# A change to a kernel

A Trainium2 kernel in raw Bass. Each change is traced through the code before it is run; then its result is given, and at the end why.

## The inputs

From the reference program:

~~~python
D_MODEL = 1024
BATCH = 1
SEQ = 256
DEPTH = 2
HEAD_DIM = 64
MIX_WIDTH = D_MODEL
DIFF_WIDTH = MIX_WIDTH // 2
DIFF_HEADS = DIFF_WIDTH // (2 * HEAD_DIM)
SWA_WIDTH = MIX_WIDTH - DIFF_WIDTH
SWA_Q_HEADS = SWA_WIDTH // HEAD_DIM
SWA_KV_HEADS = 2
SWA_GROUP = SWA_Q_HEADS // SWA_KV_HEADS
WINDOW = 128
BLOCK = 128
D_FF = ((8 * D_MODEL // 3 + 127) // 128) * 128
ROPE_THETA = 10000.0
ALPHA = (2.0 * DEPTH) ** 0.25
BETA = (8.0 * DEPTH) ** -0.25
LN_EPS = 1e-5
RMS_EPS = 1e-5
DQ = DIFF_HEADS * 2 * HEAD_DIM
DK = DIFF_HEADS * 2 * HEAD_DIM
DV = DIFF_HEADS * 2 * HEAD_DIM
SQ = SWA_Q_HEADS * HEAD_DIM
SK = SWA_KV_HEADS * HEAD_DIM
SV = SWA_KV_HEADS * HEAD_DIM
IN_COLS = DQ + DK + DV + SQ + SK + SV
CHUNK = 64
D_A = D_MODEL // 2
S5_H = 16
S5_G = D_A // S5_H
S5_P = 64
DT_MIN = 1e-3
DT_MAX = 1e-1
D_B = D_MODEL - D_A
POOL_WINDOWS = (2, 4, 8, 16)
POOL_GROUPS = len(POOL_WINDOWS)
POOL_C = D_B // POOL_GROUPS
SB_HEADS = 16
SB_HEAD_DIM = D_MODEL // SB_HEADS
TOP_K = 2
def setup_inputs(seed=0):
    out = dict(first_inputs(seed))
    for name, value in second_inputs(seed + 1).items():
        if name != "x":
            out[name + "_2"] = value
    return out
def setup_inputs(seed=0):
    import zlib
    import numpy as np
    out = dict(_drawn_inputs(seed))
    spreads = {}
    factors = {'swa_sink': 8.0,
     's5_lambda_re_2': 8.0,
     's5_b_im_2': 2.894,
     's5_c_re_2': 2.69,
     's5_c_im_2': 3.368,
     'ln_ffn_g_2': 3.963}
    for name, (base, spread) in spreads.items():
        noise = np.random.default_rng([zlib.crc32(name.encode()), seed]).standard_normal(out[name].shape)
        drawn = base * np.exp(spread * noise) if base else spread * noise
        out[name] = jnp.asarray(drawn.astype(out[name].dtype))
    for name, factor in factors.items():
        out[name] = (out[name] * factor).astype(out[name].dtype)
    return out
~~~

## The kernel

This version passes the check below. Parts that the changes do not touch are left out, as marked.

~~~python
import math
from contextlib import ExitStack, contextmanager
import numpy as np
import concourse.bass as bass
from concourse import mybir
ALU = mybir.AluOpType
ACT = mybir.ActivationFunctionType
F32 = mybir.dt.float32
F32R = mybir.dt.float32r
I32 = mybir.dt.int32
AX_X = mybir.AxisListType.X
P = 128
T = 256
TT = T // P
D = 1024
KD = D // P
DEPTH = 2
D_FF = ((8 * D // 3 + 127) // 128) * 128
HALF = 256
FF_STEPS = D_FF // HALF
UNIT = 2048
RAW = 6
# ... lines 23 to 27 left out
HD = 64
# ... lines 29 to 32 left out
WINDOW = 128
N_EXPERTS = 16
D_EXPERT = 512
# ... lines 36 to 45 stand in the diff
TP_HI = 6.28125
TP_MID = float(np.float32(TWO_PI - TP_HI) * 1.0)
# ... lines 48 to 53 stand in the diff
        self.engine, self.n, self.term = engine, {}, {}
    def __call__(self, sem, k=1):
        self.n[id(sem)] = self.n.get(id(sem), 0) + k
# ... lines 57 to 62 stand in the diff
        before = dict(self.n)
        with self.engine.Fori(0, rounds) as i:
            self.term = {id(s): i * k for s, k in per_round}
            yield i
        for s, k in per_round:
            assert self.n.get(id(s), 0) - start[id(s)] == k, (s, k, self.n.get(id(s), 0) - start[id(s)])
            self.n[id(s)] = start[id(s)] + rounds * k
        for key, n in self.n.items():
            assert key in start or n == before.get(key), "a semaphore waited for, but not named"
        self.term = {}
# ... lines 73 to 75 left out
        self.rounds = (steps - 1 - peeled) // 2
        assert peeled + 1 + 2 * self.rounds == steps
class FeedForward(Gated):
# ... lines 79 to 81 left out
        self.experts = False
    def gate_up(self, i, j, u):
        at = 2 * i + j
        if isinstance(at, int):
            return self.gate_v[u, at], self.up_v[u, at]
        return (self.gate_v[u, bass.ds(at, 1)].rearrange("o p k c -> (o p) k c"),
                self.up_v[u, bass.ds(at, 1)].rearrange("o p k c -> (o p) k c"))
    def down(self, i, j):
        at = 2 * i + j
# ... lines 91 to 95 left out
        ins = [w.rearrange("e (u k p) (j c) -> u j e p k c", p=P, u=2, c=HALF) for w in (w1, w3)]
        super().__init__(*ins, w2.rearrange("e (j k p) c -> j e p k c", p=P, k=2), MOE_STEPS, 1)
        self.experts = True
    def pick(self, v, i, j):
        e, half = i + j // EXPERT_STEPS, j % EXPERT_STEPS
# ... lines 101 to 103 left out
    def gate_up(self, i, j, u):
        return self.pick(self.gate_v[u], i, j), self.pick(self.up_v[u], i, j)
    def down(self, i, j):
        return self.pick(self.down_v, i, j)
def program(nc, a, out):
    with ExitStack() as ctx:
        def sb(name, shape, dt=F32):
            return ctx.enter_context(nc.sbuf_tensor(name, shape, dt))
        def bank(name):
            return ctx.enter_context(nc.psum_tensor(name, [P, 512], F32))
        def sem(name):
            return ctx.enter_context(nc.semaphore(name))
# ... lines 116 to 121 left out
        gate_act = sb("gate_act", [P, TT, HALF])
        h = sb("h", [P, TT, HALF])
        ht_hi = sb("ht_hi", [P, 2, T], F32R)
        ht_lo = sb("ht_lo", [P, 2, T], F32R)
        ln_gb = sb("ln_gb", [P, 2, D])
        ident = sb("ident", [P, P])
# ... lines 128 to 133 left out
        swa_mask = sb("swa_mask", [P, TT, T])
        causal = sb("causal", [P, T])
        gates = sb("gates", [P, TT, N_EXPERTS])
        small = sb("small", [P, 384])
        params = sb("params", [P, 984])
        pool_w = sb("pool_w", [P, 4, P])
        rw_hi = sb("rw_hi", [P, KD, N_EXPERTS], F32R)
        rw_lo = sb("rw_lo", [P, KD, N_EXPERTS], F32R)
# ... lines 142 to 148 stand in the diff
        unit_loaded = [sem(f"unit_loaded{i}") for i in range(RAW)]
        hi_ready = sem("hi_ready")
        lo_ready = sem("lo_ready")
        unit_used = sem("unit_used")
        const_loaded = sem("const_loaded")
        const_made = sem("const_made")
        gb_loaded = sem("gb_loaded")
        x_loaded = sem("x_loaded")
        first_half = sem("first_half")
        y_half = sem("y_half")
        gate_ready = sem("gate_ready")
        h_ready = sem("h_ready")
        h_turned = sem("h_turned")
        ht_hi_ready = sem("ht_hi_ready")
        ht_lo_ready = sem("ht_lo_ready")
# ... lines 164 to 170 left out
        dve_link = sem("dve_link")
# ... lines 172 to 212 left out
        rw_lo_ready = sem("rw_lo_ready")
        routed = sem("routed")
        route_sig = sem("route_sig")
# ... lines 216 to 221 stand in the diff
        moe = [Experts(a["moe_w1_2"][l], a["moe_w3_2"][l], a["moe_w2_2"][l]) for l in range(DEPTH)]
        def by_rows(w, rows, c0, c1):
            return w[rows[0] * P:rows[1] * P, c0:c1].rearrange("(k p) c -> p k c", p=P)
        @block.sync
        def _(sp):
            seen = Tally(sp)
            n = [0]
            def load(*pieces):
                s = n[0] % RAW
                if n[0] >= RAW:
                    sp.wait_ge(lo_ready, seen(lo_ready))
                k = pieces[0].shape[1]
                dst = raw[s][:, :].rearrange("p (k c) -> p k c", k=k)
                c = UNIT // k // len(pieces)
                for q, src in enumerate(pieces):
                    sp.dma_start(dst[:, :, q * c:(q + 1) * c], src).then_inc(unit_loaded[s], 32 // len(pieces))
                n[0] += 1
            def load_gated(w):
                def step(i, j):
                    load(*w.gate_up(i, j, 0))
                    load(*w.gate_up(i, j, 1))
                    if not isinstance(i, int) or j > 0:
                        load(w.down(i, j - 1))
# ... lines 245 to 280 left out
        def carve(tensor, at, *dims):
            n = int(np.prod(dims))
            v = tensor[:, at:at + n]
            if len(dims) == 1:
                return v
            names = "abcd"[:len(dims)]
            return v.rearrange(f"p ({' '.join(names)}) -> p {' '.join(names)}",
                               **{k: d for k, d in zip(names[1:], dims[1:])})
        freq, time_row = cst[:, C_FREQ:C_FREQ + 32], cst[:, C_TIME:C_TIME + T]
# ... lines 290 to 340 left out
        sink_e = carve(small, 16, 2, 2)
        inv = carve(small, 20, 2, 2)
        nmax = carve(small, 24, 2, 2)
        ssq = carve(small, 28, TT, DIFF_HEADS)
        srs = carve(small, 36, TT, DIFF_HEADS)
        neg_sink = carve(small, 44, DEPTH, SWA_Q)
# ... lines 347 to 360 stand in the diff
            def link(ins):
                ins.then_inc(pool_link, 1)
                pool.wait_ge(pool_link, seen(pool_link))
            def load(dst, src, to=const_loaded):
                pool.dma_start(dst, src, allow_slow_non_contiguous=True).then_inc(to, 16)
# ... lines 366 to 369 left out
            pool.memset(ident[:, :], 0.0).then_inc(pool_link, 1)
            pool.wait_ge(pool_link, seen(pool_link))
            pool.affine_select(out=ident[:, :], in_=ident[:, :], compare_op=ALU.not_equal, fill=1.0, base=0,
                               pattern=[[-1, P]], channel_multiplier=1).then_inc(const_made, 1)
# ... lines 374 to 395 left out
            pool.affine_select(out=swa_mask[:, 0, :], in_=swa_mask[:, 0, :], compare_op=ALU.is_ge, fill=FAR,
                               base=WINDOW, pattern=[[-1, T]], channel_multiplier=1).then_inc(const_made, 1)
            pool.affine_select(out=swa_mask[:, 1, :], in_=swa_mask[:, 1, :], compare_op=ALU.is_ge, fill=FAR,
                               base=WINDOW - P, pattern=[[1, T]], channel_multiplier=-1).then_inc(const_made, 1)
            pool.affine_select(out=causal[:, P:T], in_=causal[:, P:T], compare_op=ALU.is_gt, fill=FAR, base=0,
                               pattern=[[-1, P]], channel_multiplier=1).then_inc(const_made, 1)
            pool.affine_select(out=before[:, :, :], in_=before[:, :, :], compare_op=ALU.is_gt, fill=0.0, base=0,
                               pattern=[[1, N_EXPERTS], [-1, N_EXPERTS]], channel_multiplier=0).then_inc(const_made, 1)
            def ln_rstd(eps):
                pool.wait_ge(const_made, 7)
# ... lines 406 to 412 left out
            for l in range(DEPTH):
# ... lines 414 to 416 left out
                link(pool.tensor_scalar(srs, ssq, 1.0 / P, RMS_EPS, ALU.mult, ALU.add))
                pool.tensor_tensor(srs, srs, minus_half[:, 0:1].broadcast_to([P, TT, DIFF_HEADS]), ALU.pow)\
                    .then_inc(sub_rstd, 1)
# ... lines 420 to 425 stand in the diff
                ln_rstd(4 * LN_EPS)
                if l < DEPTH - 1:
# ... lines 428 to 433 left out
            for i in range(S5_TILES):
# ... lines 435 to 444 left out
                pool.tensor_tensor(st5[:, b, 0], n5[:, 0, 0], n5[:, 1, 1], ALU.subtract).then_inc(st_ready, 1)
                pool.tensor_tensor(st5[:, b, 1], n5[:, 0, 1], n5[:, 1, 0], ALU.add).then_inc(st_ready, 1)
# ... lines 447 to 467 left out
        def mm3(pe, dst, left, right, start, stop):
            pe.matmul(dst, left[0], right[0], start=start, stop=False)
            pe.matmul(dst, left[0], right[1], start=False, stop=False)
            return pe.matmul(dst, left[1], right[0], start=False, stop=stop)
        @block.tensor
        def _(pe):
            seen = Tally(pe)
            n = [0]
            def unit(k):
                s = n[0] % SPLIT
                n[0] += 1
                pe.wait_ge(lo_ready, seen(lo_ready))
                return [w[s][:, :].rearrange("p (k c) -> p k c", k=k) for w in (hi, lo)]
            def xt_part(k, t):
                return xt_hi[:, k, t * P:(t + 1) * P], xt_lo[:, k, t * P:(t + 1) * P]
            def tile(banks, parts=2, half=None):
                for u in range(parts):
                    w = unit(KD // parts)
                    width = UNIT // (KD // parts)
                    for t in range(TT):
                        for k in range(KD // parts):
                            mm = mm3(pe, banks[t][:, 0:width], xt_part(u * (KD // parts) + k, t), (w[0][:, k], w[1][:, k]),
                                     u == 0 and k == 0, u == parts - 1 and k == KD // parts - 1)
                        if t == 0 and u == parts - 1 and half is not None:
                            mm.then_inc(half, 1)
                    mm.then_inc(unit_used, 1)
# ... lines 494 to 496 left out
            def turn_h(p=False):
                if p:
                    pe.wait_ge(p_loaded, seen(p_loaded, 16))
                else:
                    pe.wait_ge(h_ready, seen(h_ready, TT))
                for k in range(2):
                    for t in range(TT):
                        mm = pe.transpose(turn_bank[0][:, k * T + t * P:k * T + (t + 1) * P], h[:, t, k * P:(k + 1) * P],
                                          ident[:, :])
                mm.then_inc(h_turned, 1)
            def down(first, last):
                w = unit(2)
                pe.wait_ge(ht_lo_ready, seen(ht_lo_ready))
                for t in range(TT):
                    for c in range(2):
                        for k in range(2):
                            left = ht_hi[:, k, t * P:(t + 1) * P], ht_lo[:, k, t * P:(t + 1) * P]
                            right = [v[:, k, c * 512:(c + 1) * 512] for v in w]
                            mm = mm3(pe, y_bank[t][c][:, :], left, right, first and k == 0, last and k == 1)
                    if t == 0 and last:
                        mm.then_inc(y_half, 1)
                mm.then_inc(unit_used, 1)
            def gated(w):
                def step(j):
                    tile(h_bank, half=first_half)
                    if j > 0:
                        down(j == 1, False)
                    turn_h()
                for j in range(w.peeled + 1):
                    step(j)
                with seen.loop(w.rounds, [(lo_ready, 6), (h_ready, 2 * TT), (ht_lo_ready, 2)]):
                    step(w.peeled + 1)
                    step(w.peeled + 2)
                n[0] += 6 * (w.rounds - 1)
                down(False, True)
            def turn_to_xt(src, ready, also=None):
                for t in range(TT):
# ... lines 534 to 537 left out
                    for b in range(2):
                        if t > 0:
                            pe.wait_ge(xt_lo_ready, seen(xt_lo_ready))
                        for k in range(4):
                            mm = pe.transpose(turn_bank[b][:, k * P:(k + 1) * P],
                                              src[:, t, (4 * b + k) * P:(4 * b + k + 1) * P], ident[:, :])
                        mm.then_inc(x_turned, 1)
# ... lines 545 to 643 left out
            def s5_and_pool():
# ... lines 645 to 681 left out
                for g in range(4):
                    pe.wait_ge(pooled, seen(pooled))
                    mm = pe.matmul(turn_bank[g // 2][:, (g % 2) * T:(g % 2 + 1) * T], pool_w[:, g, :],
                                   pool_pad[(g + 1) % 2][:, g, 16:], start=True, stop=True)
                mm.then_inc(pool_mixed, 1)
                w = unit(4)
                pe.wait_ge(xt_lo_ready, seen(xt_lo_ready))
                for m in range(4):
                    for k in range(4):
                        mm = mm3(pe, h_bank[m // 2][:, (m % 2) * T:(m % 2 + 1) * T],
                                 [v[:, k, m * P:(m + 1) * P] for v in w], (xt_hi[:, k, :], xt_lo[:, k, :]), k == 0, k == 3)
                mm.then_inc(unit_used, 1)
                pe.wait_ge(xt_lo_ready, seen(xt_lo_ready, 2))
                matrix()
            def before_experts():
                pe.wait_ge(rw_lo_ready, 1)
                for t in range(TT):
                    for k in range(KD):
                        mm = mm3(pe, h_bank[t][:, 0:N_EXPERTS], xt_part(k, t), (rw_hi[:, k, :], rw_lo[:, k, :]),
                                 k == 0, k == KD - 1)
# ... lines 702 to 712 stand in the diff
            for l in range(DEPTH):
                gated(ff[l][0])
                turn_to_xt(x, x_ready)
                hybrid(l)
                turn_to_xt(x, x_ready)
                gated(ff[l][1])
                turn_to_xt(x, x_ready)
            for l in range(DEPTH):
# ... lines 721 to 727 stand in the diff
        def _(act):
            seen = Tally(act)
            n = [0]
            def link(ins):
                ins.then_inc(act_link, 1)
                act.wait_ge(act_link, seen(act_link))
            def split(times=1):
                for _ in range(times):
                    s, r = n[0] % SPLIT, n[0] % RAW
                    act.wait_ge(unit_loaded[r], seen(unit_loaded[r], 32))
                    if n[0] >= SPLIT:
                        act.wait_ge(unit_used, seen(unit_used))
                    act.activation(hi[s][:, :], raw[r][:, :], ACT.Copy).then_inc(hi_ready, 1)
                    n[0] += 1
            def wait_units():
                act.wait_ge(unit_used, n[0] - AHEAD)
            def gated(w):
                def silu(t):
                    act.activation(gate_act[:, t], h_bank[t][:, 0:HALF], ACT.Silu).then_inc(gate_ready, 1)
                def step(j):
                    split(1 if j == 0 else 2)
                    act.wait_ge(first_half, seen(first_half))
                    silu(0)
                    act.wait_ge(unit_used, seen.ahead(unit_used, 2 if j == 0 else 1))
                    silu(1)
                    split()
                    act.wait_ge(h_turned, seen(h_turned))
                    act.activation(ht_hi[:, :, :].rearrange("p k t -> p (k t)"), turn_bank[0][:, :], ACT.Copy)\
                        .then_inc(ht_hi_ready, 1)
                for j in range(w.peeled + 1):
                    step(j)
                with seen.loop(w.rounds, [(s, 32) for s in unit_loaded] + [(unit_used, 6), (first_half, 2), (h_turned, 2)]):
                    step(1)
                    step(1)
                n[0] += 6 * (w.rounds - 1)
                if w is not moe[-1]:
                    split()
            def turned_to_xt():
# ... lines 766 to 771 left out
            def turned_rows(dsts):
                for r, dst in enumerate(dsts):
                    act.wait_ge(row_turned, seen(row_turned))
                    src = turn_bank[r % 2][:, :].rearrange("p (m t) -> p m t", m=2)
# ... lines 776 to 858 left out
            def s5_and_pool():
# ... lines 860 to 888 left out
                act.activation(xt_hi[:, 0:4, :], y5, ACT.Copy).then_inc(xt_hi_ready, 1)
# ... lines 890 to 895 left out
                act.activation(xt_hi[:, 0:4, :], y5, ACT.Copy).then_inc(xt_hi_ready, 1)
# ... lines 897 to 901 left out
                split(4)
            def before_experts(l):
                if l == 0:
                    act.activation(rw_hi[:, :, :], router_w, ACT.Copy).then_inc(rw_hi_ready, 1)
# ... lines 906 to 911 stand in the diff
                    for t in range(TT):
                        act.activation(ple_gate[:, t, j * 512:(j + 1) * 512], y_bank[t][j][:, :], ACT.Sigmoid)\
                            .then_inc(ple_sig, 1)
                act.wait_ge(h_turned, seen(h_turned))
# ... lines 916 to 921 stand in the diff
            act.wait_ge(const_made, 7)
            act.wait_ge(lam_sums, 1)
            act.activation(lam_e, lam_e, ACT.Exp).then_inc(lam_exps, 1)
            make_rope()
            for l in range(DEPTH):
                gated(ff[l][0])
# ... lines 928 to 930 left out
                gated(ff[l][1])
                turned_to_xt()
            for l in range(DEPTH):
# ... lines 934 to 940 stand in the diff
        def _(dve):
            seen = Tally(dve)
            n = [0]
            def link(ins):
                ins.then_inc(dve_link, 1)
                dve.wait_ge(dve_link, seen(dve_link))
            def split(times=1):
                for _ in range(times):
                    s, r = n[0] % SPLIT, n[0] % RAW
                    dve.wait_ge(hi_ready, seen(hi_ready))
                    dve.tensor_tensor(lo[s][:, :], raw[r][:, :], hi[s][:, :].bitcast(F32), ALU.subtract)\
                        .then_inc(lo_ready, 1)
                    n[0] += 1
            def wait_units():
                dve.wait_ge(unit_used, n[0] - AHEAD)
            def low_h():
                dve.wait_ge(ht_hi_ready, seen(ht_hi_ready))
                dve.tensor_tensor(ht_lo[:, :, :].rearrange("p k t -> p (k t)"), turn_bank[0][:, :],
                                  ht_hi[:, :, :].bitcast(F32).rearrange("p k t -> p (k t)"), ALU.subtract)\
                    .then_inc(ht_lo_ready, 1)
            def gated(w):
                def step(i, j):
                    split(1 if j == 0 else 2)
                    for t in range(TT):
                        dve.wait_ge(gate_ready, seen(gate_ready))
                        up = h_bank[t][:, HALF:2 * HALF]
                        if w.experts:
                            e = i + j // EXPERT_STEPS
                            g = gates[:, t, e:e + 1] if isinstance(e, int) else gates[:, t, bass.ds(e, 1)]
                            ins = dve.scalar_tensor_tensor(out=h[:, t], in0=up, scalar=g, in1=gate_act[:, t],
                                                           op0=ALU.mult, op1=ALU.mult)
                        else:
                            ins = dve.tensor_tensor(h[:, t], up, gate_act[:, t], ALU.mult)
                        ins.then_inc(h_ready, 1)
                    split()
                    low_h()
                for j in range(w.peeled + 1):
                    step(0, j)
                with seen.loop(w.rounds, [(hi_ready, 6), (gate_ready, 2 * TT), (ht_hi_ready, 2)]) as i:
                    step(i, w.peeled + 1)
                    step(i, w.peeled + 2)
                n[0] += 6 * (w.rounds - 1)
                if w is not moe[-1]:
                    split()
# ... lines 985 to 1166 left out
            def s5_and_pool():
# ... lines 1168 to 1248 left out
                dve.tensor_tensor(xt_lo[:, 0:4, :], y5, xt_hi[:, 0:4, :].bitcast(F32), ALU.subtract).then_inc(xt_lo_ready, 1)
# ... lines 1250 to 1253 left out
                dve.tensor_tensor(xt_lo[:, 0:4, :], y5, xt_hi[:, 0:4, :].bitcast(F32), ALU.subtract).then_inc(xt_lo_ready, 1)
                dve.wait_ge(xt_hi_ready, seen(xt_hi_ready))
                for g in range(4):
                    ins = dve.scalar_tensor_tensor(out=xt_lo[:, 4 + g, :], in0=turn_bank[g // 2][:, (g % 2) * T:(g % 2 + 1) * T],
                                                   scalar=pool_scale[:, g:g + 1], in1=xt_hi[:, 4 + g, :].bitcast(F32),
                                                   op0=ALU.mult, op1=ALU.subtract)
                ins.then_inc(xt_lo_ready, 1)
                split(4)
            def before_experts(l):
                if l == 0:
                    dve.wait_ge(rw_hi_ready, 1)
# ... lines 1265 to 1270 stand in the diff
                four = r_sel.rearrange("p t (g e) -> p (t g) e", g=N_GROUPS)
                for i, (u, v, op) in enumerate(((0, 1, ALU.max), (0, 1, ALU.min), (2, 3, ALU.max), (2, 3, ALU.min))):
                    dve.tensor_tensor(r_two[:, i], four[:, :, u], four[:, :, v], op).then_inc(dve_link, 1)
                dve.wait_ge(dve_link, seen(dve_link, 4))
                dve.tensor_tensor(r_two[:, 4], r_two[:, 0], r_two[:, 2], ALU.max).then_inc(dve_link, 1)
                dve.tensor_tensor(r_two[:, 5], r_two[:, 0], r_two[:, 2], ALU.min).then_inc(dve_link, 1)
                dve.tensor_tensor(r_two[:, 6], r_two[:, 1], r_two[:, 3], ALU.max).then_inc(dve_link, 1)
                dve.wait_ge(dve_link, seen(dve_link, 3))
# ... lines 1279 to 1281 left out
                def rank(values, t, n_values, dst):
# ... lines 1283 to 1285 left out
                    dve.tensor_tensor(g, others, mine, ALU.is_gt).then_inc(dve_link, 1)
                    dve.tensor_tensor(q, others, mine, ALU.is_equal).then_inc(dve_link, 1)
                    dve.wait_ge(dve_link, seen(dve_link, 2))
# ... lines 1289 to 1291 left out
                for t in range(TT):
                    rank(score[:, t], t, N_GROUPS, r_grp[:, t])
                    link(dve.tensor_scalar(r_grp[:, t], r_grp[:, t], 0.5, FAR, ALU.is_gt, ALU.mult))
                    away = r_grp[:, t].rearrange("p (g o) -> p g o", o=1).broadcast_to([P, N_GROUPS, 4])
                    link(dve.tensor_tensor(r_sel[:, t].rearrange("p (g e) -> p g e", g=N_GROUPS),
# ... lines 1297 to 1312 stand in the diff
                    else:
                        wait_units()
                    for c in range(2):
                        at = slice(c * 512, (c + 1) * 512)
                        ins = dve.tensor_tensor(ple_gate[:, t, at], y_bank[t][c][:, :], ple_gate[:, t, at], ALU.mult)
                        if c == 0:
                            link(ins)
                    ins.then_inc(tile_taken, 1)
# ... lines 1321 to 1326 stand in the diff
            for l in range(DEPTH):
                gated(ff[l][0])
# ... lines 1329 to 1333 left out
                gated(ff[l][1])
                norm(3 * l + 2, 2 * ALPHA, x_ready)
                low_xt()
            for l in range(DEPTH):
                (s5_and_pool, stick_breaking)[l]()
# ... lines 1339 to 1345 stand in the diff
                else:
                    norm(7 + 2 * l, 1.0, x_final, split_ahead=1)
# ... lines 1348 to 1377 left out
~~~

## The check

Each version is built for the chip and then run in the instruction-level simulator with its race detector on. The run must end, and the outputs must be finite and agree with the reference within bounds. A version can fail by a data race, a semaphore race, a deadlock, NaN or inf, wrong values, a read of memory that it has not written, or a refusal by the build. The simulator fills memory that was never written with NaN and refuses most reads of bytes that still belong to an earlier tile. The race detector takes semaphore waits and drains, with what follows from them, as order. Queue order serves between TensorE's matmuls and transposes, except in the row-tile case below; on another engine it does not order a compute instruction's write after an earlier compute instruction's read, whatever the distance. It also counts as data races, when nothing orders them, two engines on one PSUM bank and 32-partition quadrant, reads included; two matmuls from different row tiles of one tiling mode into one bank and quadrant; and two Pool instructions in which different Q7 cores both read or both write the same 16 partitions, the cores being counted from each operand's start partition. A wait on an engine's compute instruction covers its earlier compute instructions. Most reads of SBUF or PSUM bytes last written under another tensor's name are refused, padding included.

## Change 1, to the kernel above

~~~diff
--- before.py
+++ after.py
@@ -36,10 +36,13 @@
 EXPERT_STEPS = D_EXPERT // HALF
 MOE_STEPS = N_EXPERTS * EXPERT_STEPS
 N_GROUPS = 4
+SLOT_ROUNDS = (N_EXPERTS - 4) // 2
 PLE = 256
 G5, P5, H5 = 32, 64, 16
 S5_TILES = G5 * P5 // P
 POOL_WINDOWS = (2, 4, 8, 16)
+SLOTS = P
+ELSEWHERE = 4096.0
 TWO_PI = 2.0 * math.pi
 PI_IN = 3.1415925
 ROUND = 1.5 * 2.0 ** 23
@@ -48,6 +51,7 @@
 TP_MID = math.floor((TWO_PI - TP_HI) * 2.0 ** 21) / 2.0 ** 21
 TP_LO = TWO_PI - TP_HI - TP_MID
 GELU_C = 2.0 * math.sqrt(2.0 / math.pi)
+WORK_AT = 171968
 C_FREQ, C_TIME, C_COUNT, C_PAR, C_END = 0, 32, 288, 352, 354
 class Tally:
     def __init__(self, engine):
@@ -57,6 +61,10 @@
         return self.n[id(sem)] + self.term.get(id(sem), 0)
     def ahead(self, sem, k):
         return self.n.get(id(sem), 0) + k + self.term.get(id(sem), 0)
+    def save(self):
+        return dict(self.n)
+    def restore(self, saved):
+        self.n = dict(saved)
     @contextmanager
     def loop(self, rounds, per_round):
         start = {id(s): self.n.get(id(s), 0) for s, _ in per_round}
@@ -142,7 +150,9 @@
         before = sb("before", [P, N_EXPERTS, N_EXPERTS])
         half_pi = sb("half_pi", [P, 1])
         position = sb("position", [P, TT], I32)
-        work = sb("work", [P, 14336])
+        work = nc.alloc_sbuf_tensor_at("work", [P, 14336], F32, offset=WORK_AT)
+        slot_mem = nc.alloc_sbuf_tensor_at("slot_mem", [P, 11744], F32R, offset=WORK_AT)
+        overflow = sb("overflow", [P, 1], I32)
         y_bank = [[bank(f"y{t}{c}") for c in range(2)] for t in range(TT)]
         h_bank = [bank(f"h{t}") for t in range(TT)]
         turn_bank = [bank(f"turn{t}") for t in range(TT)]
@@ -216,6 +226,17 @@
         gates_ready = sem("gates_ready")
         p_loaded = sem("p_loaded")
         ple_sig = sem("ple_sig")
+        placed = sem("placed")
+        overflow_known = sem("overflow_known")
+        x_high = sem("x_high")
+        slots_ready = [sem(f"slots_ready{l}") for l in range(DEPTH)]
+        gathered = [sem(f"gathered{l}") for l in range(DEPTH)]
+        xe_ready = [sem(f"xe_ready{l}") for l in range(DEPTH)]
+        first_gates = [sem(f"first_gates{l}") for l in range(DEPTH)]
+        turn_taken = [sem(f"turn_taken{l}") for l in range(DEPTH)]
+        last_out = [sem(f"last_out{l}") for l in range(DEPTH)]
+        ye_hi_ready = [sem(f"ye_hi_ready{l}") for l in range(DEPTH)]
+        ye_lo_ready = [sem(f"ye_lo_ready{l}") for l in range(DEPTH)]
         block = ctx.enter_context(nc.Block())
         ff = [[FeedForward(a["ffn1_w_in"][l], a["ffn1_w_out"][l]), FeedForward(a["ffn2_w_in"][l], a["ffn2_w_out"][l])]
               for l in range(DEPTH)]
@@ -347,14 +368,28 @@
         s5v = [carve(small, 64 + 16 * i, 16) for i in range(20)]
         (dt5, ang5, mag5, k5, r5, sin5, cos5, phi5, abs5, lbr, lbi, den, fre, fim, tmpa, tmpb) = s5v[:16]
         ple_gate = carve(work, 0, TT, D)
-        r_s = carve(work, 4096, TT, N_EXPERTS)
-        r_sel = carve(work, 4128, TT, N_EXPERTS)
-        r_two = carve(work, 4160, 8, TT * N_GROUPS)
-        r_grp = carve(work, 4224, TT, N_GROUPS)
-        r_rank = carve(work, 4232, TT, N_EXPERTS)
-        r_sum = carve(work, 4264, TT)
-        r_gt = carve(work, 4352, N_EXPERTS, N_EXPERTS)
-        r_eq = carve(work, 4608, N_EXPERTS, N_EXPERTS)
+        r_s = carve(work, 11776, TT, N_EXPERTS)
+        r_sel = carve(work, 11808, TT, N_EXPERTS)
+        r_two = carve(work, 11840, 8, TT * N_GROUPS)
+        r_grp = carve(work, 11904, TT, N_GROUPS)
+        r_rank = carve(work, 11912, TT, N_EXPERTS)
+        r_sum = carve(work, 11944, TT)
+        r_gt = carve(work, 12032, N_EXPERTS, N_EXPERTS)
+        r_eq = carve(work, 12288, N_EXPERTS, N_EXPERTS)
+        ye = carve(slot_mem, 0, 2, D)
+        xr = carve(slot_mem, 2048, 2, TT, D)
+        xe = [carve(slot_mem, 6144 + 2048 * b, 4, 2, 2, SLOTS) for b in range(2)]
+        pick = carve(slot_mem, 10240, 2, TT, SLOTS)
+        pick_t = carve(slot_mem, 10752, 2, T)
+        tri = carve(slot_mem, 11264, 2, P)
+        ident_r = carve(slot_mem, 11520, P)
+        chosen = carve(slot_mem, 11648, TT, N_EXPERTS)
+        gates_r = carve(slot_mem, 11680, 2, TT, N_EXPERTS)
+        tri_ones = swa_mask[:, 0, :]
+        slot_of = carve(small, 64, TT, N_EXPERTS)
+        slot_gate = carve(small, 96, 2)
+        most = carve(small, 98, 1)
+        slot_row = time_row[:, 0:SLOTS]
         @block.gpsimd
         def _(pool):
             seen = Tally(pool)
@@ -420,6 +455,12 @@
                 ln_rstd(LN_EPS)
                 next_ln(a["ln_g"][l, 2], a["ln_b"][l, 2])
                 if l == DEPTH - 1:
+                    link(pool.memset(tri_ones, 1.0))
+                    link(pool.affine_select(out=tri_ones[:, 0:P], in_=tri_ones[:, 0:P], compare_op=ALU.is_ge, fill=0.0,
+                                            base=0, pattern=[[1, P]], channel_multiplier=-1))
+                    pool.affine_select(out=tri_ones[:, 0:P], in_=tri_ones[:, 0:P], compare_op=ALU.not_equal,
+                                       fill=-ELSEWHERE, base=0, pattern=[[-1, P]], channel_multiplier=1)\
+                        .then_inc(const_made, 1)
                     for i, n in enumerate(("re", "im")):
                         load(b_nat[:, i], a[f"s5_b_{n}_2"][0].rearrange("(i g) p h -> (g p) i h", g=2), s5_loaded)
                         load(c_nat[:, i], a[f"s5_c_{n}_2"][0].rearrange("(c g) h p -> (g h) c p", c=4), s5_loaded)
@@ -702,11 +743,121 @@
                     mm.then_inc(routed, 1)
                 for j in range(2):
                     tile([y_bank[t][j] for t in range(TT)])
+                pe.wait_ge(gates_ready, seen(gates_ready))
+                products = ((0, tri[:, 0], 0, True, True), (1, tri[:, 1], 0, True, False), (1, tri[:, 0], 1, False, True),
+                            (2, tri[:, 1], 0, True, False), (2, tri[:, 1], 1, False, True))
+                for at, left, t, start, stop in products:
+                    mm = pe.matmul(h_bank[0][:, at * N_EXPERTS:(at + 1) * N_EXPERTS], left, chosen[:, t], start=start,
+                                   stop=stop)
+                mm.then_inc(placed, 1)
                 turn_h(p=True)
                 pe.wait_ge(ple_sig, seen(ple_sig, 2 * TT))
                 down(True, True)
-                pe.wait_ge(gates_ready, seen(gates_ready))
                 pe.wait_ge(tile_taken, seen(tile_taken, TT))
+            def experts(l):
+                pe.wait_ge(overflow_known, l + 1)
+                before, n_before = seen.save(), n[0]
+                with pe.If(pe.value_load(overflow[0:1, 0:1], min_val=0, max_val=1) == 0):
+                    gathered_experts(l)
+                seen.restore(before)
+                after, n[0] = n[0], n_before
+                with pe.Else():
+                    gated(moe[l])
+                assert n[0] == after
+            def gathered_experts(l):
+                turn, into_h, z = turn_bank[0], h_bank[0], (h_bank[1], turn_bank[1])
+                def gather(q, b, dst):
+                    for part in range(2):
+                        for m in range(2):
+                            at = (2 * part + m) * SLOTS
+                            for t in range(TT):
+                                mm = pe.matmul(dst[:, at:at + SLOTS], xr[:, part, t, (2 * q + m) * P:(2 * q + m + 1) * P],
+                                               pick[:, b, t, :], start=t == 0, stop=t == TT - 1)
+                    mm.then_inc(gathered[l], 1)
+                def gates_by_slot(b):
+                    for t in range(TT):
+                        for part in range(2):
+                            mm = pe.matmul(turn[:, T:T + N_EXPERTS], pick[:, b, t, :], gates_r[:, part, t, :],
+                                           start=t == 0 and part == 0, stop=t == TT - 1 and part == 1)
+                    return mm
+                def gate_up(b, u):
+                    w = unit(4)
+                    for k in range(4):
+                        q, m = (4 * u + k) // 2, k % 2
+                        mm = mm3(pe, into_h[:, :], (xe[b][:, q, 0, m, :], xe[b][:, q, 1, m, :]), (w[0][:, k], w[1][:, k]),
+                                 u == 0 and k == 0, u == 1 and k == 3)
+                    mm.then_inc(unit_used, 1)
+                def down_slots(first, done):
+                    w = unit(2)
+                    pe.wait_ge(ht_lo_ready, seen(ht_lo_ready))
+                    for c in range(2):
+                        for k in range(2):
+                            mm = mm3(pe, z[c][:, :], (ht_hi[:, k, 0:SLOTS], ht_lo[:, k, 0:SLOTS]),
+                                     [v[:, k, c * 512:(c + 1) * 512] for v in w], first and k == 0, not first and k == 1)
+                    mm.then_inc(done, 1)
+                def scatter(b, first, last):
+                    pe.wait_ge(ye_lo_ready[l], seen(ye_lo_ready[l], 2))
+                    for t in range(TT):
+                        for c in range(2):
+                            for part in range(2):
+                                mm = pe.matmul(y_bank[t][c][:, :], pick_t[:, b, t * P:(t + 1) * P],
+                                               ye[:, part, c * 512:(c + 1) * 512], start=first and part == 0,
+                                               stop=last and part == 1)
+                        if t == 0 and last:
+                            mm.then_inc(y_half, 1)
+                    if last:
+                        mm.then_inc(unit_used, 1)
+                def step(e, s, prev=True, next_=True):
+                    b = e % 2
+                    gate_up(b, 0)
+                    pe.wait_ge(turn_taken[l], seen(turn_taken[l]))
+                    if next_:
+                        if s == 0:
+                            pe.wait_ge(slots_ready[l], seen(slots_ready[l]))
+                        gather(2 * s, 1 - b, turn)
+                    gate_up(b, 1)
+                    if next_:
+                        pe.wait_ge(xe_ready[l], seen(xe_ready[l]))
+                        gather(2 * s + 1, 1 - b, turn)
+                    if s == 1:
+                        if prev:
+                            scatter(1 - b, isinstance(prev, str), False)
+                        down_slots(True, unit_used)
+                    elif prev:
+                        down_slots(False, unit_used)
+                    pe.wait_ge(h_ready, seen(h_ready, TT))
+                    if next_:
+                        pe.wait_ge(xe_ready[l], seen(xe_ready[l]))
+                    for k in range(2):
+                        mm = pe.transpose(turn[:, k * P:(k + 1) * P], h[:, 0, k * P:(k + 1) * P], ident[:, :])
+                    if s == 0:
+                        for t in range(TT):
+                            mm = pe.matmul(turn[:, T + t * P:T + (t + 1) * P], pick[:, b, t, :], ident_r, start=True,
+                                           stop=True)
+                    elif next_:
+                        mm = gates_by_slot(1 - b)
+                    mm.then_inc(h_turned, 1)
+                pe.wait_ge(slots_ready[l], seen(slots_ready[l]))
+                for q, dst in enumerate((turn, into_h) + z):
+                    gather(q, 0, dst)
+                pe.wait_ge(xe_ready[l], seen(xe_ready[l], 4))
+                gates_by_slot(0).then_inc(first_gates[l], 1)
+                for s in range(2):
+                    step(0, s, prev=False)
+                for s in range(2):
+                    step(1, s, prev="first")
+                with seen.loop(SLOT_ROUNDS, [(lo_ready, 12), (h_ready, 4 * TT), (ht_lo_ready, 4), (slots_ready[l], 2),
+                                             (xe_ready[l], 8), (turn_taken[l], 4), (ye_lo_ready[l], 4)]):
+                    for e in range(2, 4):
+                        for s in range(2):
+                            step(e, s)
+                n[0] += 12 * (SLOT_ROUNDS - 1)
+                for s in range(2):
+                    step(14, s)
+                for s in range(2):
+                    step(15, s, next_=False)
+                down_slots(False, last_out[l])
+                scatter(1, False, True)
             pe.wait_ge(const_made, 1)
             pe.wait_ge(x_loaded, 16)
             turn_to_xt(x, None)
@@ -721,7 +872,7 @@
                 (s5_and_pool, stick_breaking)[l]()
                 turn_to_xt(x, x_ready)
                 before_experts()
-                gated(moe[l])
+                experts(l)
                 if l < DEPTH - 1:
                     turn_to_xt(x, x_ready)
         @block.scalar
@@ -906,6 +1057,8 @@
                 for t in range(TT):
                     act.wait_ge(routed, seen(routed))
                     act.activation(r_s[:, t], h_bank[t][:, 0:N_EXPERTS], ACT.Sigmoid).then_inc(route_sig, 1)
+                for t in range(TT):
+                    act.activation(xr[:, 0, t], x[:, t, :], ACT.Copy).then_inc(x_high, 1)
                 for j in range(2):
                     split(2)
                     wait_units()
@@ -916,6 +1069,62 @@
                 act.activation(ht_hi[:, :, :].rearrange("p k t -> p (k t)"), turn_bank[0][:, :], ACT.Copy)\
                     .then_inc(ht_hi_ready, 1)
                 split()
+            def experts(l):
+                act.wait_ge(overflow_known, l + 1)
+                before, n_before = seen.save(), n[0]
+                with act.If(act.value_load(overflow[0:1, 0:1], min_val=0, max_val=1) == 0):
+                    gathered_experts(l)
+                seen.restore(before)
+                after, n[0] = n[0], n_before
+                with act.Else():
+                    gated(moe[l])
+                assert n[0] == after
+            def gathered_experts(l):
+                z = h_bank[1], turn_bank[1]
+                def copy_xe(b, q, src):
+                    act.wait_ge(gathered[l], seen(gathered[l]))
+                    act.activation(xe[b][:, q].rearrange("p a m c -> p (a m c)"), src[:, :], ACT.Copy)\
+                        .then_inc(xe_ready[l], 1)
+                def high_ye():
+                    for c in range(2):
+                        act.activation(ye[:, 0, c * 512:(c + 1) * 512], z[c][:, :], ACT.Copy).then_inc(ye_hi_ready[l], 1)
+                def step(e, s, prev=True, next_=True):
+                    b = e % 2
+                    if s == 1 or prev:
+                        split()
+                    if next_:
+                        copy_xe(1 - b, 2 * s, turn_bank[0])
+                    split()
+                    act.wait_ge(first_half, seen(first_half))
+                    act.activation(gate_act[:, 0], h_bank[0][:, 0:HALF], ACT.Silu).then_inc(gate_ready, TT)
+                    if next_:
+                        copy_xe(1 - b, 2 * s + 1, turn_bank[0])
+                    split()
+                    act.wait_ge(h_turned, seen(h_turned))
+                    act.activation(ht_hi[:, :, 0:SLOTS], turn_bank[0][:, 0:2 * SLOTS].rearrange("p (k c) -> p k c", k=2),
+                                   ACT.Copy).then_inc(ht_hi_ready, 1)
+                    if s == 0 and prev:
+                        high_ye()
+                for q, src in enumerate((turn_bank[0], h_bank[0]) + z):
+                    copy_xe(0, q, src)
+                for s in range(2):
+                    step(0, s, prev=False)
+                for s in range(2):
+                    step(1, s)
+                with seen.loop(SLOT_ROUNDS, [(s, 64) for s in unit_loaded] + [(unit_used, 12), (first_half, 4),
+                                                                              (h_turned, 4), (gathered[l], 8)]):
+                    for e in range(2, 4):
+                        for s in range(2):
+                            step(e, s)
+                n[0] += 12 * (SLOT_ROUNDS - 1)
+                for s in range(2):
+                    step(14, s)
+                for s in range(2):
+                    step(15, s, next_=False)
+                act.wait_ge(last_out[l], 1)
+                high_ye()
+                if l < DEPTH - 1:
+                    split()
             split(AHEAD)
             turned_to_xt()
             act.wait_ge(const_loaded, 16 * N_LOADS)
@@ -934,7 +1143,7 @@
                 (s5_and_pool, stick_breaking)[l]()
                 turned_to_xt()
                 before_experts(l)
-                gated(moe[l])
+                experts(l)
                 if l < DEPTH - 1:
                     turned_to_xt()
         @block.vector
@@ -1265,6 +1474,11 @@
                     dve.tensor_tensor(rw_lo[:, :, :], router_w, rw_hi[:, :, :].bitcast(F32), ALU.subtract)\
                         .then_inc(rw_lo_ready, 1)
                 split(1)
+                if l == 0:
+                    dve.wait_ge(const_made, 8)
+                dve.tensor_copy(tri.rearrange("p a c -> p (a c)"), tri_ones).then_inc(dve_link, 1)
+                link(dve.tensor_copy(ident_r, ident[:, :]))
+                dve.wait_ge(dve_link, seen(dve_link))
                 dve.wait_ge(route_sig, seen(route_sig, TT))
                 bias = router_b.rearrange("p (o e) -> p o e", o=1).broadcast_to([P, TT, N_EXPERTS])
                 link(dve.tensor_tensor(r_sel, r_s, bias, ALU.add))
@@ -1297,16 +1511,30 @@
                                            r_sel[:, t].rearrange("p (g e) -> p g e", g=N_GROUPS), away, ALU.add))
                     rank(r_sel[:, t], t, N_EXPERTS, r_rank[:, t])
                     link(dve.tensor_scalar(r_rank[:, t], r_rank[:, t], 1.5, None, ALU.is_lt))
+                    dve.tensor_copy(chosen[:, t], r_rank[:, t]).then_inc(dve_link, 1)
+                    dve.wait_ge(dve_link, seen(dve_link))
                     link(dve.tensor_tensor(r_rank[:, t], r_rank[:, t], r_s[:, t], ALU.mult))
                     link(dve.tensor_reduce(r_sum[:, t:t + 1], r_rank[:, t], AX_X, ALU.add))
                     link(dve.reciprocal(r_sum[:, t:t + 1], r_sum[:, t:t + 1]))
                     ins = dve.tensor_scalar(gates[:, t], r_rank[:, t], r_sum[:, t:t + 1], None, ALU.mult)
-                    if t == 0:
-                        link(ins)
-                ins.then_inc(gates_ready, 1)
+                    link(ins)
+                link(dve.tensor_copy(gates_r[:, 0], gates[:, :, :]))
+                dve.tensor_tensor(gates_r[:, 1], gates[:, :, :], gates_r[:, 0].bitcast(F32), ALU.subtract)\
+                    .then_inc(gates_ready, 1)
                 split(3)
                 low_h()
                 split()
+                dve.wait_ge(x_high, seen(x_high, TT))
+                for t in range(TT):
+                    dve.tensor_tensor(xr[:, 1, t], x[:, t, :], xr[:, 0, t].bitcast(F32), ALU.subtract)
+                dve.wait_ge(placed, l + 1)
+                dve.tensor_scalar(slot_of, h_bank[0][:, 0:TT * N_EXPERTS].rearrange("p (t e) -> p t e", t=TT), ELSEWHERE,
+                                  None, ALU.add).then_inc(dve_link, 1)
+                link(dve.tensor_reduce(most, h_bank[0][:, TT * N_EXPERTS:(TT + 1) * N_EXPERTS], AX_X, ALU.max))
+                dve.wait_ge(dve_link, seen(dve_link))
+                dve.tensor_scalar(overflow[:, :], most, SLOTS + 0.5, None, ALU.is_gt).then_inc(overflow_known, 1)
+                for e in range(2):
+                    pick_slots(l, e, e)
                 for t in range(TT):
                     if t == 0:
                         dve.wait_ge(y_half, seen(y_half))
@@ -1321,6 +1549,71 @@
                     dve.wait_ge(tile_taken, seen(tile_taken))
                     link(dve.scalar_tensor_tensor(out=x[:, t, :], in0=x[:, t, :], scalar=ALPHA, in1=ple_gate[:, t, :],
                                                   op0=ALU.mult, op1=ALU.add))
+            def pick_slots(l, e, b):
+                for t in range(TT):
+                    col = slot_of[:, t, e:e + 1] if isinstance(e, int) else slot_of[:, t, bass.ds(e, 1)]
+                    ins = dve.tensor_scalar(pick[:, b, t, :], slot_row, col, None, ALU.is_equal)
+                ins.then_inc(slots_ready[l], 1)
+            def experts(l):
+                dve.wait_ge(overflow_known, l + 1)
+                before, n_before = seen.save(), n[0]
+                with dve.If(dve.value_load(overflow[0:1, 0:1], min_val=0, max_val=1) == 0):
+                    gathered_experts(l)
+                seen.restore(before)
+                after, n[0] = n[0], n_before
+                with dve.Else():
+                    gated(moe[l])
+                assert n[0] == after
+            def gathered_experts(l):
+                turn, z = turn_bank[0], (h_bank[1], turn_bank[1])
+                def gates_by_slot(e, b):
+                    col = turn[:, T + e:T + e + 1] if isinstance(e, int) else turn[:, bass.ds(e + T, 1)]
+                    dve.tensor_copy(slot_gate[:, b:b + 1], col).then_inc(turn_taken[l], 1)
+                def low_ye():
+                    for c in range(2):
+                        dve.wait_ge(ye_hi_ready[l], seen(ye_hi_ready[l]))
+                        at = slice(c * 512, (c + 1) * 512)
+                        dve.tensor_tensor(ye[:, 1, at], z[c][:, :], ye[:, 0, at].bitcast(F32), ALU.subtract)\
+                            .then_inc(ye_lo_ready[l], 1)
+                def step(e, b, s, prev=True, next_=True, after_next=True):
+                    if s == 1 or prev:
+                        split()
+                    if s == 1 and after_next:
+                        pick_slots(l, e + 2, b)
+                    split()
+                    dve.wait_ge(gate_ready, seen(gate_ready, TT))
+                    dve.wait_ge(turn_taken[l], seen(turn_taken[l]))
+                    dve.scalar_tensor_tensor(out=h[:, 0], in0=h_bank[0][:, HALF:2 * HALF], scalar=slot_gate[:, b:b + 1],
+                                             in1=gate_act[:, 0], op0=ALU.mult, op1=ALU.mult).then_inc(h_ready, TT)
+                    split()
+                    dve.wait_ge(ht_hi_ready, seen(ht_hi_ready))
+                    dve.tensor_tensor(ht_lo[:, :, 0:SLOTS], turn[:, 0:2 * SLOTS].rearrange("p (k c) -> p k c", k=2),
+                                      ht_hi[:, :, 0:SLOTS].bitcast(F32), ALU.subtract).then_inc(ht_lo_ready, 1)
+                    if s == 0:
+                        dve.tensor_copy(pick_t[:, b, :], turn[:, T:2 * T]).then_inc(turn_taken[l], 1)
+                        if prev:
+                            low_ye()
+                    elif next_:
+                        gates_by_slot(e + 1, 1 - b)
+                dve.wait_ge(first_gates[l], 1)
+                gates_by_slot(0, 0)
+                for s in range(2):
+                    step(0, 0, s, prev=False)
+                for s in range(2):
+                    step(1, 1, s)
+                with seen.loop(SLOT_ROUNDS, [(hi_ready, 12), (gate_ready, 4 * TT), (ht_hi_ready, 4), (turn_taken[l], 4),
+                                             (ye_hi_ready[l], 4)]) as i:
+                    for b in range(2):
+                        for s in range(2):
+                            step(2 * i + (2 + b), b, s)
+                n[0] += 12 * (SLOT_ROUNDS - 1)
+                for s in range(2):
+                    step(14, 0, s, after_next=False)
+                for s in range(2):
+                    step(15, 1, s, next_=False, after_next=False)
+                low_ye()
+                if l < DEPTH - 1:
+                    split()
             split(AHEAD)
             low_xt()
             make_tables()
@@ -1339,7 +1632,7 @@
                 norm(6 + 2 * l, ALPHA, x_ready)
                 low_xt()
                 before_experts(l)
-                gated(moe[l])
+                experts(l)
                 if l < DEPTH - 1:
                     norm(7 + 2 * l, 1.0, x_ready)
                     low_xt()
~~~

### Trace

1. The diff, hunk by hunk.
- Constants: SLOT_ROUNDS = 6, SLOTS = 128, ELSEWHERE = 4096, WORK_AT = 171968. `Tally` gains `save` and `restore`.
- Memory: `work` moves to a fixed offset, `slot_mem` (F32R) shares that offset, and `overflow` [P,1] I32 is new.
- Semaphores: `placed`, `overflow_known`, `x_high`, and eight per-layer families.
- Views: the router scratch moves to work 11776 and up; `ye`, `xr`, `xe`, `pick`, `pick_t`, `tri`, `ident_r`, `chosen` and `gates_r` lie in `slot_mem`; `slot_of`, `slot_gate` and `most` lie in `small`.
- Pool: builds `tri_ones` in `swa_mask[:, 0]`, the eighth `const_made`.
- PE: `products` into h_bank[0]; `experts` with If/Else; `gathered_experts`.
- ACT: `x_high` copies, `experts`, `gathered_experts`.
- DVE: `tri`, `chosen`, `gates_r`, `xr` low parts, `slot_of`, `overflow`, `pick_slots`, `experts`, `gathered_experts`.
- All three engines call `experts(l)` where they called `gated(moe[l])`.

2. Memory. `work` ends at 171968 + 57344 = 229312, below 224 KiB = 229376. `slot_mem` takes 11744 words and the router scratch starts at word 11776, so those two do not overlap. `ple_gate` (words 0 to 2047) shares bytes with `ye`. Could `ye` be read under the wrong name? Its halves are written by `high_ye` and `low_ye` before `scatter` waits `ye_lo_ready`. That closes it. `tri`, `ident_r`, `chosen`, `gates_r`, `xr` and `pick` are each rewritten under `slot_mem` in every `before_experts`. The allocator's treatment of the remaining space cannot be totalled from the printed lines.

3. Slot numbers. `affine_select` keeps 1 where column ≥ partition, then puts -4096 on the diagonal. `tri[:, 0]` as the stationary operand therefore gives, per token, the count of earlier chosen tokens minus 4096 if that token is chosen. Adding ELSEWHERE leaves the count for a chosen token and at least 4096 for the others. Group 1 adds the total of tile 0 through the ones matrix, and group 2 is the full total. Does a later `start=True` in the same bank spoil an earlier group? The Trainium skill's PSUM page says the first-matmul flag clears bits and not data over the bank; each group here finishes before the next opens, so the sums survive.

4. `before_experts` ordering. h_bank[0] is overwritten by `products` after `gates_ready`, which DVE raises after waiting `route_sig`, so ACT's reads are over. DVE reads the counts after `placed`. `xr[:, 0]` is waited through `x_high`. The writes of `xr[:, 1]` carry no increment, but the later `pick_slots` increments `slots_ready` on the same engine, and a wait on that covers them. `tri_ones` is read after `const_made` ≥ 8, and Pool raises the eighth with its last select.

5. The branch. `overflow` is 1 only if some expert's total exceeds 128.5. There are 256 tokens × 2 choices = 512 choices over 16 experts, 32 on average. The taken arm should be `== 0`, so `gathered_experts` runs. The actual maximum is data and is not printed.

6. PE unit counts. Each `step` calls `gate_up` twice; an expert has two steps and two downs, hence 6 units, and 16 × 6 = 96. The `unit_used` increments are 64 from `gate_up`, 31 from `down_slots`, and 1 from the final `scatter` in place of `last_out`: 96. The middle loop has 6 rounds × 12 units = 72; experts 0, 1, 14 and 15 give 24. The count agrees.

7. The first trip, expert 0, s = 0. ACT runs `copy_xe` four times into `xe[0]`, raising `xe_ready` to 4. PE then runs `gates_by_slot(0).then_inc(first_gates[l], 1)`, and DVE's copy raises `turn_taken` to 1. PE step: `gate_up(0, 0)`, wait `turn_taken` 1, wait `slots_ready` 2, `gather(0, 1, turn)`, `gate_up(0, 1)`, wait `xe_ready` 5, `gather(1, 1, turn)`, then `pe.wait_ge(h_ready, seen(h_ready, TT))`.

ACT step: no first split as `prev` is False, then `copy_xe(1, 0, ...)` which raises `xe_ready` to 5, one split, then `act.wait_ge(first_half, seen(first_half))`.

8. Who raises `first_half` here? In `tile` it comes from `mm.then_inc(half, 1)`, with `half=first_half` passed in `gated`. In the new PE arm the increments are: `gather` → `gathered[l]`; `gate_up` → `mm.then_inc(unit_used, 1)` for both values of u; `down_slots` → `unit_used` or `last_out`; `scatter` → `y_half` and `unit_used`; `step` → `h_turned`; and `first_gates`. None raises `first_half`. ACT's loop, however, names `(first_half, 4)` and waits 2 per expert, 32 in the arm.

9. Could a surplus satisfy it? Each `gated` step gives one increment through `tile(h_bank, half=first_half)` and takes one wait through `seen(first_half)`, so feed-forward layers leave none. The `tile` calls printed in `before_experts` pass no half. The `Tally` carries the cumulative count, so ACT asks for one more than has been raised. Left-out lines may use the semaphore, but nothing printed gives 32 spare increments for each layer.

10. What follows? ACT stops before `Silu`, so `gate_ready` is not raised. DVE stops at `dve.wait_ge(gate_ready, seen(gate_ready, TT))` and never raises `h_ready`. PE stops at its `h_ready` wait after `gather(1, 1, turn)`. PE has no later instruction it can reach, so no increment can free ACT. The sync queue soon stalls on `lo_ready`. This holds on every schedule of that arm.

11. Remaining places, briefly. `z` accumulates with `down_slots(True)` at s = 1 and finishes at the next expert's s = 0; `scatter` waits `ye_lo_ready` before `z` is rewritten. `ht_hi` is rewritten after `h_turned`, which follows the earlier down in the PE queue. Loop totals match: `gathered` 8, `xe_ready` 8, `turn_taken` 4, `slots_ready` 2. No other fault was met.

12. Weighing. The missing producer of `first_half` stops ACT, DVE and PE in the first gathered expert of layer 0, on every schedule. The only escape would be overflow in both layers, or unseen surplus increments. No earlier race or build refusal showed up in the printed lines. The forecast is a hang.

Verdict before the run: it deadlocks (chance of passing: 4 in 100).

### Result

The version deadlocked.

~~~text
DeadlockException: Deadlock detected!
simulate(): machine quiescent with 9 timeline(s) still parked — deadlock:
  Core 0: DVE waits for ACT, ACT waits for PE, PE waits for DVE.
  The program has branches, so an instruction said to be still to come may never run.
  Core 0: DVE is stuck at I-12049 (EventSemaphore, just before kernel.py:1586): gate_ready (Sem115) is 88 and must be >= 90. ACT I-9187 (Activation, kernel.py:1099) would add 2, but comes 2 instructions after I-9186, where ACT is stuck; 39 more instructions would add to it.
  Core 0: ACT is stuck at I-9186 (EventSemaphore, just before kernel.py:1099): first_half (Sem113) is 44 and must be >= 45. PE I-5736 (Matmult, kernel.py:512) would add 1, but comes 749 instructions after I-4860, where PE is stuck; 7 more instructions would add to it.
  Core 0: PE is stuck at I-4860 (EventSemaphore, just before kernel.py:832): h_ready (Sem116) is 88 and must be >= 90. DVE I-12050 (TensorScalarPtr, kernel.py:1586) would add 2, but comes 1 instruction after I-12049, where DVE is stuck; 39 more instructions would add to it.
  Core 0: PL is stuck at I-1086 (TensorScalarPtr, kernel.py:443): var_ready (Sem120) is 14 and must be >= 15. DVE I-12430 (BNStatsAggregate, kernel.py:1208) would add 1, but comes 186 instructions after I-12049, where DVE is stuck; 5 more instructions would add 
~~~

## Trying a fix

Steps 8 to 10 found this fault. ACT's wait for `first_half` is at 44 of 45, from 4 × 11 feed-forward steps. The wait for `gate_ready` (88 of 90) then holds DVE, and that for `h_ready` (88 of 90) holds PE. The arm owes 32 increments of `first_half`.

~~~diff
--- before.py
+++ after.py
@@ -787,4 +787,6 @@
                         mm = mm3(pe, into_h[:, :], (xe[b][:, q, 0, m, :], xe[b][:, q, 1, m, :]), (w[0][:, k], w[1][:, k]),
                                  u == 0 and k == 0, u == 1 and k == 3)
+                        if u == 1 and k == 2:
+                            mm.then_inc(first_half, 1)
                     mm.then_inc(unit_used, 1)
                 def down_slots(first, done):
@@ -1097,4 +1099,5 @@
                     split()
                     act.wait_ge(first_half, seen(first_half))
+                    act.wait_ge(unit_used, seen.ahead(unit_used, 1 if s == 1 or prev else 2))
                     act.activation(gate_act[:, 0], h_bank[0][:, 0:HALF], ACT.Silu).then_inc(gate_ready, TT)
                     if next_:
~~~

Each step raises `first_half` once, so both arms add 32 and the loop's 4 holds. The product at k = 2 carries it, so no matmul needs two increments. The added `unit_used` wait, 1 ahead or 2 in the first step as in `gated`, covers the last product before `Silu` reads the bank. The main risk is a race or wrong value later in the arm, which the hang hid. The printed counts balance, so a pass is likely. Chance of passing: 82 in 100.

The patched version passed the check.

The run confirms that the arm now ends without a race and with outputs in bounds; the patched version was not run on a chip. The patch cures the fault and keeps both arms and all their overlap. The `unit_used` wait is what covers the last product. `first_half`, raised one product early, frees ACT's wait and keeps the two arms' counts equal; it orders nothing that the `unit_used` wait does not. Neither hunk was run alone, and which arm layer 1 took is not printed.

## Why change 1 failed

The rule comes from the code: a wait needs an increment on the path taken. Before the change, `tile(h_bank, half=first_half)` on PE and ACT's wait stood in the same `gated` step, so each wait had its producer. `gate_up` took over the work of `tile` without that increment.

A chip would hang too; the Trainium skill's page on debugging hangs lists unsatisfiable semaphore waits as a cause.

The trace in hindsight. The forecast was right, by the real cause. Step 8 decided it, by listing every increment of the new PE arm and finding none on `first_half`; step 10 gave the cycle that the message prints.

The result settles two doubts. Step 5 left the branch open: ACT stopped at the wait just before the `Silu` of the gathered arm, so layer 0 did not overflow. Step 9 allowed for surplus increments in left-out lines: the semaphore held exactly what the feed-forward steps raise, so there were none.

Step 2 left the space total open because lines are left out; the build got past it, since the program ran. Step 11 met no other fault in the rest of the arm, and the pass of the patched version agrees.

To carry over. When a new branch replaces a producer loop, list for each semaphore waited for in that branch the instructions on the path taken that raise it to the count asked. They may stand in the same branch of another engine, before the branch, as the first two increments of `slots_ready` do, or on a queue that has no branch. Where the code after the branch uses one count for both arms, that count must also hold whichever arm ran.
